# A change to a kernel

A Trainium2 kernel in Tile for eight cores. Each change is traced through the code before it is run; then its result is given, and at the end why.

## The inputs

From the reference program:

~~~python
D_MODEL = 2048
BATCH = 1
SEQ = 512
DEPTH = 1
N_META = 16
CHUNK = 64
N_HEADS_A = 8
HEAD_DIM_K = 128
HEAD_DIM_V = 128
QK_DIM = N_HEADS_A * HEAD_DIM_K
V_DIM = N_HEADS_A * HEAD_DIM_V
CONV_K = 4
POOL_WINDOWS = (2, 4, 8, 16)
N_POOL_GROUPS = 4
POOL_GROUP_DIM = 256
POOL_DIM = N_POOL_GROUPS * POOL_GROUP_DIM
FFN_DIM = -(-(8 * D_MODEL) // (3 * 256)) * 256
RMS_EPS = 1e-6
L2_EPS = 1e-6
IN_SIZES = (QK_DIM, QK_DIM, V_DIM, V_DIM, N_HEADS_A, N_HEADS_A, POOL_DIM, D_MODEL, D_MODEL)
IN_DIM = QK_DIM * 2 + V_DIM * 2 + N_HEADS_A * 2 + POOL_DIM + D_MODEL * 2
kernel_name = 'hybrid_gated_deltanet_multiscale_pool_block'
_drawn_inputs = setup_float32
def setup_float32(seed: int = 0) -> dict:
    key = jax.random.key(0)
    ks = jax.random.split(key, 20)
    f32 = jnp.float32
    nrm = lambda k, shape, scale: jax.random.normal(k, shape, f32) * scale
    gain = lambda k, shape: 1.0 + 0.02 * jax.random.normal(k, shape, f32)
    dt_init = jnp.exp(jax.random.uniform(ks[5], (DEPTH, N_HEADS_A), f32, np.log(1e-3), np.log(1e-1)))
    return {
        'x': nrm(ks[0], (BATCH, SEQ, D_MODEL), 1.0),
        'meta_tokens': nrm(ks[1], (N_META, D_MODEL), 1.0),
        'norm_mix_w': gain(ks[2], (DEPTH, D_MODEL)),
        'w_in': nrm(ks[3], (DEPTH, D_MODEL, IN_DIM), D_MODEL ** -0.5),
        'conv_w': nrm(ks[4], (DEPTH, CONV_K, 2 * QK_DIM + V_DIM), CONV_K ** -0.5),
        'a_log': jnp.log(jax.random.uniform(ks[6], (DEPTH, N_HEADS_A), f32, 1.0, 16.0)),
        'dt_bias': dt_init + jnp.log(-jnp.expm1(-dt_init)),
        'o_norm_w': gain(ks[7], (DEPTH, HEAD_DIM_V)),
        'w_proj_a': nrm(ks[8], (DEPTH, V_DIM, D_MODEL), V_DIM ** -0.5),
        'pool_w': nrm(ks[9], (DEPTH, N_POOL_GROUPS, POOL_GROUP_DIM, POOL_GROUP_DIM), POOL_GROUP_DIM ** -0.5),
        'pool_scale': gain(ks[10], (DEPTH, POOL_DIM)),
        'w_proj_b': nrm(ks[11], (DEPTH, POOL_DIM, D_MODEL), POOL_DIM ** -0.5),
        'w_out': nrm(ks[12], (DEPTH, D_MODEL, D_MODEL), D_MODEL ** -0.5),
        'norm_ffn_w': gain(ks[13], (DEPTH, D_MODEL)),
        'w_ffn_gate': nrm(ks[14], (DEPTH, D_MODEL, FFN_DIM), D_MODEL ** -0.5),
        'w_ffn_up': nrm(ks[15], (DEPTH, D_MODEL, FFN_DIM), D_MODEL ** -0.5),
        'w_ffn_down': nrm(ks[16], (DEPTH, FFN_DIM, D_MODEL), FFN_DIM ** -0.5),
        'norm_final_w': gain(ks[17], (D_MODEL,)),
    }
def setup_float32(seed=0):
    import zlib
    import numpy as np
    out = dict(_drawn_inputs(seed))
    spreads = {}
    factors = {'norm_mix_w': 3.821,
     'o_norm_w': 27.66,
     'pool_scale': 22.708,
     'norm_ffn_w': 14.935,
     'norm_final_w': 7.997}
    for name, (base, spread) in spreads.items():
        noise = np.random.default_rng([zlib.crc32(name.encode()), seed]).standard_normal(out[name].shape)
        drawn = base * np.exp(spread * noise) if base else spread * noise
        out[name] = __import__('jax').numpy.asarray(drawn.astype(out[name].dtype))
    for name, factor in factors.items():
        out[name] = (out[name] * factor).astype(out[name].dtype)
    return out
def setup_inputs():
    return {k: jnp.asarray(v).astype(jnp.bfloat16) for k, v in setup_float32(0).items()}
~~~

## The kernel

This version passes the check below. Parts that the changes do not touch are left out, as marked.

~~~python
import numpy as np
import ml_dtypes
import concourse.bass as bass
from concourse import mybir
BF = mybir.dt.bfloat16
F32 = mybir.dt.float32
OP = mybir.AluOpType
AF = mybir.ActivationFunctionType
ET = mybir.EngineType
GROUPS = [list(range(8))]
C3 = ("core_a", "core_b", "hbm")
def input_shard_spec():
# ... lines 13 to 27 left out
def _consts():
# ... lines 29 to 33 left out
    for l in range(7):
        b = 1 << l
        masks.append(((i // (2 * b) == j // (2 * b)) & ((i // b) % 2 == 1) & ((j // b) % 2 == 0)).astype(np.float32))
# ... lines 37 to 39 left out
    cb = np.stack([ident, np.ones((128, 128), np.float32)] + masks + [mt, ms], axis=1).astype(bf)
    cf = np.stack([up, mt, ms, ident, np.ones((128, 128), np.float32)], axis=1).astype(np.float32)
# ... lines 42 to 44 left out
    for g in range(4):
        win = 2 << g
        pw[g, :, 0] = ((s <= t) & (t - s < win)) / win - (s == t)
        pw[g, :, 1] = ((t + 128 - s) < win) / win
        sm = np.arange(16)[:, None]
        pw[g, :16, 2] = ((t + 16 - sm) < win) / win
    return cb, cf, pw.astype(bf)
def _spec():
    t = {}
    def a(name, shape, dt, b, d):
        t[name] = (shape, dt, b, d)
    a("cb", [11, 128], BF, 0, 9)
# ... lines 57 to 85 stand in the diff
    a("onw", [1], BF, 1, 5)
    a("adt", [2], BF, 0, 3)
    a("nfw", [2], BF, 1, 7)
    a("nff", [2], F32, 1, 7)
# ... lines 90 to 96 left out
    a("w_dt", [4, 256], BF, 7, 9)
    for n in "kqv":
        a("pre" + n, [531], BF, 0, 4)
    a("kT", [528], BF, 2, 5)
# ... lines 101 to 108 stand in the diff
    for n in ("af",):
        a(n, [2], F32, 1, 3)
    a("nega", [1], F32, 1, 3)
    for n in ("t1", "t2", "gg", "beta", "gc", "gl", "eg", "ekd", "egl", "beg", "nke", "r2", "br2", "rr"):
# ... lines 113 to 127 left out
    a("vb", [4, 128], BF, 3, 5)
    a("vbm", [128], BF, 3, 5)
# ... lines 130 to 134 left out
    for l in range(2):
        for g in range(2):
            a(f"RT{g}{l}", [2, 2, 128], BF, 4, 5)
            a(f"X{g}{l}", [2, 128], BF, 4, 4)
        a(f"RTm{l}", [2, 1, 16], BF, 4, 5)
        a(f"Xm{l}", [1, 16], BF, 4, 4)
# ... lines 141 to 151 stand in the diff
        a(f"S32{c}", [128], F32, 5, 5)
        a(f"Sb{c}", [128], BF, 5, 5)
        a(f"vn{c}", [128], BF, 5, 5)
    a("nw", [4, 128], BF, 5, 5)
    for h in range(2):
        a(f"so{h}", [256], BF, 5, 5)
# ... lines 158 to 164 stand in the diff
            a(f"mg{h}{ct}", [256], BF, 6, 7)
            a(f"mall{h}{ct}", [8, 256], BF, 5, 7)
            a(f"hw{h}{ct}", [256], BF, 7, 8)
            a(f"hall{h}{ct}", [8, 256], BF, 6, 8)
# ... lines 169 to 206 left out
def kernel(tc, ins, outs):
# ... lines 208 to 210 left out
    cb_d = nc.inline_tensor(cb_np, name="cbconst")
    cf_d = nc.inline_tensor(cf_np, name="cfconst")
    pw_d = nc.inline_tensor(pw_np, name="pwconst")
    V, S, P, G, SY = nc.vector, nc.scalar, nc.tensor, nc.gpsimd, nc.sync
# ... lines 215 to 222 left out
    ):
        tiles = {}
        def T(name, parts=128):
            if name not in tiles:
                shape, dt, b, d = spec[name]
                tiles[name] = pool.tile([parts] + shape, dt, offset=offs_[name], name="t_" + name)
            return tiles[name]
        def ps(shape, tag, dt=F32):
            nb = {"a": 3, "b": 2, "c": 2, "d": 1}[tag]
            return psum.tile(shape, dt, tag=tag, bufs=nb, name="ps" + tag)
        def mm(o, l, r, st, sp):
            return P.matmul(o, lhsT=l, rhs=r, start=st, stop=sp)
        def after(inst, dep):
            tc.add_manual_dep(inst.ins, dep.ins.name, SYNC, reason="queue order")
            return inst
# ... lines 238 to 346 stand in the diff
        t1, t2, gg, beta = T("t1"), T("t2"), T("gg"), T("beta")
        V.tensor_scalar(t1[:], ab[:, :, 1], af[:, 1:2], None, op0=OP.add)
        S.activation(t2[:], t1[:], AF.Abs)
        S.activation(t2[:], t2[:], AF.Exp, scale=-1.0)
        S.activation(t2[:], t2[:], AF.Ln, bias=1.0)
        V.scalar_tensor_tensor(t1[:], t1[:], 0.0, t2[:], op0=OP.max, op1=OP.add)
        V.tensor_scalar(gg[:], t1[:], nega[:], -1.0, op0=OP.mult, op1=OP.mult)
        S.activation(beta[:], ab[:, :, 0], AF.Exp, scale=-1.0)
        gB = T("gB")
# ... lines 356 to 364 stand in the diff
                r = mm(p[:], w[:, kt], hnk(kt), kt == 0, kt == 15)
            return r
# ... lines 367 to 372 stand in the diff
        pgb = ps([128, 4, 128], "c")
        for c in range(4):
            mm(pgb[:, c], gB[:, c], cf[:, 0], True, True)
        gc, gl = T("gc"), T("gl")
# ... lines 377 to 380 left out
        S.copy(gbs[:], pgb[:])
        dT, dS, dSm = T("dT"), T("dS"), T("dSm", 16)
        V.scalar_tensor_tensor(dSm[:], pgc[0:16, 128:144], gc[0:16, 4:5], cb[0:16, 10, 0:16], op0=OP.subtract, op1=OP.add)
        for c in range(4):
            V.scalar_tensor_tensor(dS[:, c], pgb[:, c], gc[:, c:c + 1], cb[:, 10], op0=OP.subtract, op1=OP.add)
        G.tensor_tensor(dT[:], gbs[:], gc[:, 0:4].unsqueeze(2).to_broadcast([128, 4, 128]), op=OP.subtract)
        G.tensor_tensor(dT[:], dT[:], cb[:, 9:10].to_broadcast([128, 4, 128]), op=OP.add)
        DS, DT, DSm, egb = T("DS"), T("DT"), T("DSm", 16), T("egb")
# ... lines 389 to 395 stand in the diff
        S.activation(DSm[:], dSm[:], AF.Exp, scale=-1.0)
        S.activation(DS[:], dS[:], AF.Exp, scale=-1.0)
# ... lines 398 to 409 stand in the diff
        part(pq, w_q, 0)
        kT, qT, vt, vm = T("kT"), T("qT"), T("vt"), T("vm", 16)
        pc = ps([128, 512], "b")
        for j in range(4):
            mm(pc[:], dg[:, 4 + j], pre["k"][:, 16 + j:528 + j], j == 0, j == 3)
        for j in range(4):
            mm(pmeta[:, 3], dg[:, 4 + j], pre["k"][:, j:16 + j], j == 0, j == 3)
        S.activation(kT[:, 0:16], pmeta[:, 3], AF.Silu)
        S.activation(kT[:, 16:528], pc[:], AF.Silu)
        for i in range(2):
            S.activation(tg[:, i], tg[:, i], AF.Tanh, scale=0.5)
        sk, sqq = T("sk"), T("sqq")
        V.tensor_tensor(sk[:], kT[:], kT[:], op=OP.mult)
        part(pq, w_q, 1)
        part(pq, w_q, 2)
        q_last = part(pq, w_q, 3)
# ... lines 426 to 428 left out
        after(SY.dma_start(out=poolw[:], in_=ins["pool_w"][0, 0].rearrange("(k p) n -> p k n", p=128)), q_last)
        SY.dma_start(out=pscale[:], in_=ins["pool_scale"][0].rearrange("(p o) -> p o", o=1))
        SY.dma_start(out=onw[:], in_=ins["o_norm_w"][0].rearrange("(p o) -> p o", o=1))
        SY.dma_start(out=nfw[:], in_=ins["norm_ffn_w"][0].rearrange("(k p) -> p k", p=128))
        SY.dma_start(out=wfin[:], in_=ins["norm_final_w"][:].partition_broadcast(128))
        w_a, w_b, w_o = T("w_a"), T("w_b"), T("w_o")
        SY.dma_start(out=w_b[:], in_=ins["w_proj_b"][0].rearrange("(k p) n -> p k n", p=128))
# ... lines 436 to 444 stand in the diff
        for c in range(4):
            mm(pgr[:, c], kx[c], kx[c], True, True)
        pgrm = ps([128, 512], "c")
        mm(pgrm[0:16, 0:16], kT[:, 0:16], kT[:, 0:16], True, True)
        for c in range(4):
            mm(pgrm[:, 16 + c:17 + c], sk[:, 16 + 128 * c:144 + 128 * c], ones[:, 0:1], True, True)
        mm(pgrm[0:16, 20:21], sk[:, 0:16], ones[:, 0:1], True, True)
        nke, r2, br2, rr = T("nke"), T("r2"), T("br2"), T("rr")
        G.memset(nke[:, 4:5], 1.0)
        V.tensor_scalar(nke[:, 0:4], pgrm[:, 16:20], 1e-6, None, op0=OP.add)
# ... lines 455 to 460 stand in the diff
        def offmask(l, eng):
            t = T(f"off{l % 4}")
            eng.tensor_tensor(t[:], A[:], cb[:, 2 + l:3 + l, :].to_broadcast([128, 4, 128]), op=OP.mult)
            return t
        def offmask_m(l):
            t = T(f"offm{l}", 16)
            G.tensor_tensor(t[:], Am[:].unsqueeze(1), cb[0:16, 2 + l:3 + l, 0:16], op=OP.mult)
            return t
# ... lines 469 to 490 stand in the diff
                    queue.pop(0)()
        def add(f, *a):
# ... lines 493 to 499 stand in the diff
                hold["cq"] = ps([128, 512], "a")
            mm(hold["cq"][:], dg[:, j], pre["q"][:, 16 + j:528 + j], j == 0, j == 3)
            if j == 3:
                S.activation(qT[:], hold["cq"][:], AF.Silu)
                V.scalar_tensor_tensor(sqq[:], qT[:], 16384e-6, qT[:], op0=OP.mult, op1=OP.mult)
                G.tensor_tensor(qd[:], qT[:], egb[:], op=OP.mult)
        def unit_v(kt):
            if kt == 0:
                hold["v"] = ps([128, 512], "a")
# ... lines 509 to 515 stand in the diff
                hold["cv"] = ps([128, 4, 128], "a")
            for j in range(4):
# ... lines 518 to 556 stand in the diff
            pzb = ps([128, 512], "a")
            for k in range(2):
                mm(pzb[:], poolw[:, k], pair[:, k], k == 0, k == 1)
            V.tensor_scalar(zb[:], pzb[:], psf[:], None, op0=OP.mult)
            cc.remote_dma_broadcast_einops(zball[:], zb[:], remote_sem=cc.sems[1], repeat="R p f -> S p R f")
            cc.wait_inc(cc.sems[1], 16, acquire=[zball[:]])
        def unit_z(kt):
            if kt == 0:
                hold["z"] = ps([128, 512], "a")
# ... lines 566 to 582 stand in the diff
            if r == 0:
                ybp[ct] = ps([128, 512], "a")
            mm(ybp[ct][:], w_b[:, r, 128 * ct:128 * ct + 128], zball[:, r], r == 0, r == 7)
        for kt in range(16):
            add(unit_v, kt)
            if kt == 4:
                add(evac_q)
        for j in range(4):
            add(conv_q, j)
        for kt in range(16):
# ... lines 593 to 610 stand in the diff
        def ibc(n, p):
            return cb[0:p, 0:1, 0:p].to_broadcast([p, n, p])
        def xstep(l, o, RT, n, p, tag, nm):
            px = ps([p, n, p], tag)
            for c in range(n):
                mm(px[:, c], o[c], cb[0:p, 0, 0:p] if l == 0 else RT[:, 0, c], True, True)
            X = T(f"X{nm}{l % 2}", p) if l else None
            if l:
                if p == 16:
                    V.tensor_copy(X[:], px[:])
                else:
                    S.copy(X[:], px[:])
            return px, X
        def rstep(l, o, RT, px, X, n, p, tag, nm, last):
# ... lines 625 to 631 left out
            for c in range(n):
                mm(pr[:, 0, c], RT[:, 1, c], X[:, c], True, True)
                if not last:
                    mm(pr[:, 1, c], X[:, c], RT[:, 1, c], True, True)
            V.tensor_tensor(new[:, 0:m], RT[:, 0:m], pr[:], op=OP.subtract)
            return new
        RT = [None, None]
        RTm = None
# ... lines 640 to 653 stand in the diff
                fill(2)
            if l >= 3:
                xm_ = xstep(l - 3, [offm[l - 3][:, 0]], RTm, 1, 16, "d", "m")
            for g in range(2):
                RT[g] = rstep(l, off[l][:, 2 * g:2 * g + 2], RT[g], xs[g][0], xs[g][1], 2, 128, "c", str(g), l == 6)
                fill(2)
            if l >= 3:
                RTm = rstep(l - 3, offm[l - 3][:], RTm, xm_[0], xm_[1], 1, 16, "d", "m", l == 6)
            if l + 3 < 7:
                off[l + 3] = offmask(l + 3, G)
            if l == 0:
                V.tensor_scalar(kdm[:], ptr[0:16, 4], ekd[0:16, 4:5], None, op0=OP.mult)
                V.tensor_tensor(kbg[:], ptr[:, 0:4], beg[:, 0:4].unsqueeze(2).to_broadcast([128, 4, 128]), op=OP.mult)
                V.tensor_tensor(kd[:], ptr[:, 0:4], ekd[:, 0:4].unsqueeze(2).to_broadcast([128, 4, 128]), op=OP.mult)
            if l == 4:
                ppt = ps([128, 4, 128], "b")
# ... lines 670 to 682 stand in the diff
            mm(pnw[:, c], kbg[:, c], Rf(c), True, True)
        pvm = ps([128, 512], "d")
        mm(pvm[0:16, 0:128], RTm[:, 0, 0], vbm[:], True, True)
        vnm = T("vnm", 16)
        V.tensor_copy(vnm[:], pvm[0:16, 0:128])
        V.tensor_scalar(nw[:], pnw[:], -1.0, None, op0=OP.mult)
        pS1 = ps([128, 128], "d")
        mm(pS1[:], kdm[:], vnm[:], True, True)
# ... lines 691 to 697 stand in the diff
            for cl in range(2):
                c = 2 * hf + cl
                pvn = ps([128, 128], "c")
                mm(pvn[:], Rf(c), vb[:, c], True, False)
# ... lines 702 to 705 left out
                fill(2)
                if c < 3:
# ... lines 708 to 710 left out
                    V.scalar_tensor_tensor(Sbn[:], S32[:], egl[:, c:c + 1], pSn[:], op0=OP.mult, op1=OP.add)
                    V.scalar_tensor_tensor(S32n[:], S32[:], egl[:, c:c + 1], pSn[:], op0=OP.mult, op1=OP.add)
                    Sb, S32 = Sbn, S32n
                mm(po[:, cl], vn[:], PT[:, c], False, True)
                fill(2)
            so, oz, lo, of = T(f"so{hf}"), T(f"oz{hf}"), T(f"lo{hf}"), T(f"of{hf}")
            pof = po[:].rearrange("p a b -> p (a b)")
            tk = slice(256 * hf, 256 * hf + 256)
            S.activation(so[:], pof, AF.Square)
            V.tensor_tensor(oz[:], pof, zw[:, tk], op=OP.mult)
            fill(3)
# ... lines 722 to 724 left out
            S.activation(lo[:], pso[:], AF.Ln, scale=1.0 / 128, bias=eq)
            S.activation(lo[:], lo[:], AF.Exp, scale=-0.5)
            V.tensor_tensor(of[:], oz[:], lo[:], op=OP.mult)
            cc.remote_dma_broadcast_einops(oall[hf][:], of[:], remote_sem=cc.sems[2 + hf], repeat="R p f -> S p R f")
# ... lines 729 to 735 stand in the diff
            S.activation(tg[:, i], tg[:, i], AF.Tanh, scale=0.5)
        for ct in range(2):
            for h in range(2):
                tk = slice(256 * h, 256 * h + 256)
                V.scalar_tensor_tensor(m2[h][:, ct], tg[:, 2 + ct, tk], 1.0, ybp[ct][:, tk], op0=OP.add, op1=OP.mult)
        xT = T("xT")
        ptx = ps([128, 2, 512], "b", BF)
        for r in range(8):
            for ct in range(2):
                P.transpose(ptx[:, ct, 64 * r:64 * r + 64], xg[:, r, 128 * ct:128 * ct + 128], cb[0:64, 0, 0:64])
# ... lines 746 to 751 left out
        cc3 = tc.collective(replica_groups=GROUPS, shared_outs=[t[:] for h in range(2) for t in mall[h]], sems=4,
                            stream="mrg")
        cc = cc3.__enter__()
        for hf in range(2):
            tk = slice(256 * hf, 256 * hf + 256)
            m1 = T(f"m1{hf}")
            for ct in range(2):
                mg = T(f"mg{hf}{ct}")
                pya = ps([128, 256], "a")
                for r in range(8):
                    mm(pya[:], w_a[:, r, 128 * ct:128 * ct + 128], oall[hf][:, r], r == 0, r == 7)
                V.scalar_tensor_tensor(m1[:, ct], tg[:, ct, tk], 1.0, pya[:], op0=OP.add, op1=OP.mult)
                V.tensor_tensor(mg[:], m1[:, ct], m2[hf][:, ct], op=OP.add)
                cc.remote_dma_broadcast_einops(mall[hf][ct][:], mg[:], remote_sem=cc.sems[2 * hf + ct],
                                               repeat="R p f -> S p R f")
        for hf in range(2):
            for ct in range(2):
                cc.wait_inc(cc.sems[2 * hf + ct], 16, acquire=[mall[hf][ct][:]])
        cc3.__exit__(None, None, None)
        gsrc = ins["w_ffn_gate"][0].rearrange("(k p) n -> p k n", p=128)
        usrc = ins["w_ffn_up"][0].rearrange("(k p) n -> p k n", p=128)
        w_gu = [T(f"w_gu{j}") for j in range(4)]
        chain = []
        def paced(inst, lag=2):
            if len(chain) >= lag:
                after(inst, chain[-lag])
            chain.append(inst)
        for j in range(4):
            k4 = slice(4 * j, 4 * j + 4)
            paced(SY.dma_start(out=w_gu[j][:, :, 0:704], in_=gsrc[:, k4]))
            paced(SY.dma_start(out=w_gu[j][:, :, 704:768], in_=usrc[:, k4, 640:704]))
            paced(SY.dma_start(out=w_gu[j][:, :, 768:1408], in_=usrc[:, k4, 0:640]))
        w_d, w_dt = T("w_d"), T("w_dt")
        h2b = [T(f"h2b{h}") for h in range(2)]
        cc4 = tc.collective(
            replica_groups=GROUPS,
            shared_outs=[t[:] for h in range(2) for t in hall[h]] + [t[:] for t in st]
            + [t[:] for h in range(2) for t in act[h]] + [t[:] for t in tail], sems=18, stream="ffn")
        cc = cc4.__enter__()
        def sumsq(hf):
            hs = T(f"hs{hf}")
            pst = ps([128, 2], "d")
            for t in range(2):
                for ct in range(2):
                    mm(pst[:, t:t + 1], hs[:, ct, 128 * t:128 * t + 128], cb[:, 1, 0:1], ct == 0, ct == 1)
            sst = T(f"sst{hf}")
            V.tensor_copy(sst[:], pst[:])
            cc.remote_dma_broadcast_einops(st[hf][:], sst[:], remote_sem=cc.sems[4 + hf], repeat="R p f -> S p R f")
            G.tensor_copy(h2b[hf][:], T(f"h2{hf}")[:])
        for hf in range(2):
            tk = slice(256 * hf, 256 * hf + 256)
            h2, hs = T(f"h2{hf}"), T(f"hs{hf}")
            for ct in range(2):
# ... lines 805 to 809 left out
                V.scalar_tensor_tensor(h2[:, ct], pw[:], 0.5, xT[:, ct, tk], op0=OP.mult, op1=OP.add)
                V.tensor_scalar(hw[:], h2[:, ct], nff[:, ct:ct + 1], None, op0=OP.mult)
                cc.remote_dma_broadcast_einops(hall[hf][ct][:], hw[:], remote_sem=cc.sems[2 * hf + ct],
                                               repeat="R p f -> S p R f")
                S.activation(hs[:, ct], h2[:, ct], AF.Square)
# ... lines 815 to 817 left out
        S.preload_act_table_set("natural_log_exp_and_others")
        for hf in range(2):
            for ct in range(2):
                cc.wait_inc(cc.sems[2 * hf + ct], 16, acquire=[hall[hf][ct][:]])
            cc.wait_inc(cc.sems[4 + hf], 16, acquire=[st[hf][:]])
        rbc = [T(f"rbc{h}") for h in range(2)]
        t2t = [T(f"tt{h}") for h in range(2)]
        def rstd(hf):
            rs, dgr = T(f"rs{hf}"), T(f"dgr{hf}")
            V.tensor_reduce(rs[:], st[hf][:].rearrange("p r t -> p t r"), axis=mybir.AxisListType.X, op=OP.add)
            S.activation(rs[:], rs[:], AF.Ln, scale=1.0 / 2048, bias=e6)
            S.activation(rs[:], rs[:], AF.Exp, scale=-0.5)
            for t in range(2):
                V.tensor_scalar(dgr[:, t], cf[:, 3], rs[:, t:t + 1], None, op0=OP.mult)
        def rstd2(hf):
            dgr = T(f"dgr{hf}")
            prb = ps([128, 2, 128], "d")
            for t in range(2):
                mm(prb[:, t], cf[:, 4], dgr[:, t], True, True)
            V.tensor_copy(rbc[hf][:], prb[:].rearrange("p a b -> p (a b)"))
        def wdload(dep):
            dsrc = ins["w_ffn_down"][0]
            for r in range(8):
                i = SY.dma_start(out=w_d[:, r], in_=dsrc[r * 704:r * 704 + 640, :].rearrange("(i p) n -> p i n", p=128))
                if r == 0:
                    after(i, dep)
            dtl = dsrc.rearrange("(r x) n -> x r n", x=704)
            SY.dma_start(out=w_dt[0:64], in_=dtl[640:704, 0::2, :])
            SY.dma_start(out=w_dt[64:128], in_=dtl[640:704, 1::2, :])
        korder = [2 * r + c for c in range(2) for r in range(8)]
        def gu(dst, hf, c0):
            for n, k in enumerate(korder):
                i = mm(dst, w_gu[k // 4][:, k % 4, c0:c0 + 128], hall[hf][k % 2][:, k // 2], n == 0, n == 15)
# ... lines 851 to 857 left out
        for hf in range(2):
            ptl = ps([128, 256], "a")
            tl_last = gu(ptl[:], hf, 640)
            if hf == 0:
# ... lines 862 to 864 left out
                S.preload_act_table_set("silu_and_others")
            gs, sg, us, ac = temps()
            V.tensor_tensor(gs[0:64], ptl[0:64], rbc[hf][0:64], op=OP.mult)
            S.activation(sg[0:64], gs[0:64], AF.Silu)
# ... lines 869 to 871 left out
            cc.remote_dma_broadcast_einops(tail[hf][:], ac[0:64, :], remote_sem=cc.sems[s0], repeat="R p f -> S p R f")
            for i in range(5):
# ... lines 874 to 878 left out
                if i == 2:
                    cc.wait_inc(cc.sems[s0], 16, acquire=[tail[hf][:]])
# ... lines 881 to 884 left out
                S.activation(sg[:], gs[:], AF.Silu)
                V.tensor_tensor(us[:], pg[:, 1], rbc[hf][:], op=OP.mult)
                V.tensor_tensor(ac[:], us[:], sg[:], op=OP.mult)
                cc.remote_dma_broadcast_einops(act[hf][i][:], ac[:], remote_sem=cc.sems[s0 + 1 + i],
                                               repeat="R p f -> S p R f")
        for hf in range(2):
            s0 = 6 + 6 * hf
            for i in range(5):
                cc.wait_inc(cc.sems[s0 + 1 + i], 16, acquire=[act[hf][i][:]])
        cc4.__exit__(None, None, None)
        S.preload_act_table_set("natural_log_exp_and_others")
        fal = [T(f"fal{i}") for i in range(4)]
        cc5 = tc.collective(replica_groups=GROUPS, shared_outs=[t[:] for t in fal], sems=4, stream="fin")
        cc = cc5.__enter__()
        def final(n):
            rf = T(f"rf{n}")
            V.tensor_reduce(rf[:], fal[n][:, :, 256:258].bitcast(F32).rearrange("p r t -> p t r"),
                            axis=mybir.AxisListType.X, op=OP.add)
            S.activation(rf[:], rf[:], AF.Ln, scale=1.0 / 2048, bias=e6)
            S.activation(rf[:], rf[:], AF.Exp, scale=-0.5)
            ot = T(f"ot{n % 2}")
            V.tensor_scalar(ot[:], fal[n][:, :, 0:256], rf[:], None, op0=OP.mult)
            SY.dma_start(out=out[0, 128 * n:128 * n + 128, :], in_=ot[:].rearrange("p r c -> p (r c)"))
        for hf in range(2):
            for t in range(2):
                tt = slice(128 * t, 128 * t + 128)
# ... lines 911 to 920 left out
                S.activation(fj[:], pd[:], AF.Square, accum_out=fs[:, 256:258].bitcast(F32))
                V.tensor_tensor(fs[:, 0:256], pd[:], wfin[:], op=OP.mult)
                cc.remote_dma_broadcast_einops(fal[n][:].bitcast(F32), fs[:].bitcast(F32), remote_sem=cc.sems[n],
                                               repeat="R p f -> S p R f")
                cc.wait_inc(cc.sems[n], 16, acquire=[fal[n][:]])
# ... lines 926 to 928 left out
        cc5.__exit__(None, None, None)
~~~

## The check

Each version is built for the chip and then run in the instruction-level simulator with its race detector on. The run must end, and the outputs must be finite and agree with the reference within bounds. A version can fail by a data race, a semaphore race, a deadlock, NaN or inf, wrong values, a read of memory that it has not written, or a refusal by the build. The simulator fills memory that was never written with NaN and refuses most reads of bytes that still belong to an earlier tile. Tile gives a tile its slot at its first write; tiles of one tag take their slots in the order in which the code first writes them, while other ready work may be reordered; a deadlock over slots is found when the kernel is built.

## Change 1, to the kernel above

~~~diff
--- before.py
+++ after.py
@@ -57,29 +57,34 @@
     a("cf", [5, 128], F32, 0, 8)
     a("epst", [4], F32, 0, 9)
     a("xm", [2048], BF, 0, 3)
-    a("sq", [2048], BF, 0, 0)
-    a("ss", [4], F32, 0, 0)
-    a("wn", [16], BF, 0, 0)
+    a("sq", [2048], BF, 0, 1)
+    a("ss", [4], F32, 0, 1)
+    a("wn", [16], BF, 0, 1)
     a("warm", [512], BF, 0, 1)
     a("wnr", [128], BF, 0, 0)
-    a("w_ab", [16, 16], BF, 0, 1)
-    a("diag", [80], BF, 0, 0)
+    a("of32", [128], F32, 0, 1)
+    a("diagf", [64], F32, 0, 1)
+    a("rsb", [64], F32, 0, 1)
+    a("rbx", [8, 64], F32, 0, 5)
+    a("rt", [4], F32, 0, 3)
+    a("zr", [512], BF, 4, 4)
+    a("diag", [16], BF, 0, 1)
     a("hm", [16, 16], BF, 0, 4)
     for j in range(4):
         a(f"hx{j}", [4, 64], BF, 0, 1)
         a(f"hn{j}", [8, 4, 64], BF, 0, 5)
-        a(f"hc{j}", [4, 8, 64], BF, 1, 4)
+        a(f"hc{j}", [4, 8, 64], BF, 1, 2)
     a("xg", [8, 256], BF, 0, 4)
     a("w_k", [16, 128], BF, 0, 2)
     a("w_q", [16, 128], BF, 0, 2)
     a("w_v", [16, 128], BF, 0, 4)
-    a("w_vp", [16, 128], BF, 0, 4)
+    a("w_vp", [16, 144], BF, 0, 2)
     a("cw", [3, 4], BF, 0, 4)
     a("dg", [12, 128], BF, 1, 4)
     a("w_z", [16, 128], BF, 1, 4)
     a("w_g0", [16, 256], BF, 0, 1)
     a("w_g1", [16, 256], BF, 2, 5)
-    a("pwc", [3, 128], BF, 0, 4)
+    a("pwc", [3, 128], BF, 0, 3)
     a("poolw", [2, 128], BF, 1, 5)
     a("pscale", [1], BF, 1, 5)
     a("psf", [1], F32, 1, 5)
@@ -101,8 +106,8 @@
     a("qT", [512], BF, 2, 5)
     a("vt", [4, 128], BF, 2, 5)
     a("vm", [128], BF, 2, 5)
-    a("pS", [4, 128], BF, 2, 5)
-    a("pm", [128], BF, 2, 5)
+    a("pS", [4, 128], BF, 1, 3)
+    a("pm", [128], BF, 1, 3)
     a("ab", [5, 2], F32, 0, 3)
     a("sk", [528], BF, 2, 3)
     a("sqq", [512], BF, 2, 5)
@@ -141,11 +146,11 @@
     a("zs", [512], BF, 3, 4)
     a("zw", [512], BF, 3, 5)
     a("tg", [4, 512], BF, 1, 6)
-    a("pooled", [512], BF, 4, 5)
-    a("pall", [8, 512], BF, 4, 5)
+    a("pooled", [512], BF, 2, 4)
+    a("pall", [8, 512], BF, 2, 4)
     a("pair", [2, 512], BF, 4, 5)
     a("zb", [512], BF, 4, 5)
-    a("zball", [8, 512], BF, 4, 6)
+    a("zball", [8, 512], BF, 2, 6)
     a("xT", [2, 512], BF, 4, 7)
     a("vnm", [128], BF, 5, 5)
     for c in range(5):
@@ -158,7 +163,7 @@
         a(f"oz{h}", [256], F32, 5, 5)
         a(f"lo{h}", [256], F32, 5, 5)
         a(f"of{h}", [256], BF, 5, 6)
-        a(f"oall{h}", [8, 256], BF, 4, 6)
+        a(f"oall{h}", [8, 256], BF, 2, 6)
         a(f"m1{h}", [2, 256], F32, 6, 6)
         a(f"m2{h}", [2, 256], F32, 5, 6)
         for ct in range(2):
@@ -238,109 +243,132 @@
         xm = T("xm", 80)
         cb, cf, wn = T("cb"), T("cf"), T("wn")
         ident, ones = cb[:, 0, :], cb[:, 1, :]
-        sq, ss, diag, hm, xg = T("sq", 80), T("ss", 80), T("diag", 80), T("hm"), T("xg", 64)
+        sq, ss, hm, xg = T("sq", 80), T("ss", 80), T("hm"), T("xg", 64)
+        diag, diagf, rsb, rbx, of32 = T("diag", 80), T("diagf", 64), T("rsb"), T("rbx"), T("of32", 64)
         hx = [T(f"hx{j}") for j in range(4)]
         hn = [T(f"hn{j}") for j in range(4)]
         SY.dma_start(out=xm[0:64], in_=ins["x"][0])
-        SY.dma_start(out=xm[64:80], in_=ins["meta_tokens"][:, :])
+        cc1 = tc.collective(replica_groups=GROUPS, shared_outs=[t[:] for t in hn] + [xg[:], rbx[:]], sems=6, stream="hn")
+        cc = cc1.__enter__()
+        wnr = T("wnr", 16)
+        S.dma_start(out=cb[:, 0:2], in_=cb_d[:, 0:2, :])
+        S.dma_start(out=wnr[:], in_=ins["norm_mix_w"][0].rearrange("(k p) -> k p", p=128))
         S.preload_act_table_set("natural_log_exp_and_others")
         warm = T("warm")
         V.memset(warm[:], 0.0)
-        cc1 = tc.collective(replica_groups=GROUPS, shared_outs=[t[:] for t in hn] + [xg[:]], sems=5, stream="hn")
-        cc = cc1.__enter__()
         def warmup(n):
             pwm = ps([128, 512], "b")
             for _ in range(n):
                 mm(pwm[:], warm[:, 0:128], warm[:], True, True)
-        warmup(6)
-        wnr = T("wnr", 16)
-        S.dma_start(out=cb[:, 0:2], in_=cb_d[:, 0:2, :])
-        S.dma_start(out=wnr[:], in_=ins["norm_mix_w"][0].rearrange("(k p) -> k p", p=128))
+        pid = SY.partition_id()
+        vpid = V.partition_id()
         win = ins["w_in"][0].rearrange("(k p) n -> p k n", p=128)
-        w_ab = T("w_ab")
-        S.dma_start(out=w_ab[:], in_=win[:, :, 4096:4112])
-        pid = SY.partition_id()
+        def wload(dst, col, n, ks=slice(0, 16)):
+            return SY.dma_start(out=dst, in_=win[:, ks, bass.ds(pid * n + col, n)])
+        w_g = [T("w_g0"), T("w_g1")]
+        wload(w_g[0][:, 0:8], 5136, 256, slice(0, 8))
+        SY.dma_start(out=xm[64:80], in_=ins["meta_tokens"][:, :])
+        epst = T("epst")
+        for i, v in enumerate([1e-6, 1.28e-10, 1.0]):
+            G.memset(epst[:, i:i + 1], v)
+        G.memset(of32[:], 1.0)
+        e6, eq, e1 = epst[:, 0:1], epst[:, 1:2], epst[:, 2:3]
         gpid = G.partition_id()
-        vpid = V.partition_id()
-        def wload(dst, col, n):
-            return SY.dma_start(out=dst, in_=win[:, :, bass.ds(pid * n + col, n)])
-        w_g = [T("w_g0"), T("w_g1")]
-        wload(w_g[0][:], 5136, 256)
-        cw = T("cw")
-        for s in range(3):
-            SY.dma_start(
-                out=cw[:, s], in_=ins["conv_w"][0][:, bass.ds(pid * 128 + s * 1024, 128)].rearrange("j c -> c j"))
-        epst = T("epst")
-        for i, v in enumerate([1e-6, 1.28e-10]):
-            G.memset(epst[:, i:i + 1], v)
-        e6, eq = epst[:, 0:1], epst[:, 1:2]
         pre = {}
         for nm in "kqv":
             pre[nm] = T("pre" + nm)
             G.memset(pre[nm][:, 0:3], 0.0)
         ab = T("ab")
         G.memset(ab[:], 0.0)
+        warmup(6)
         pwn = ps([128, 16], "d", BF)
         P.transpose(pwn[:], wnr[:], cb[0:16, 0, 0:16])
-        warmup(4)
-        S.activation(sq[:, 0:1100], xm[:, 0:1100], AF.Square, accum_out=ss[:, 0:1])
-        V.scalar_tensor_tensor(sq[:, 1100:2048], xm[:, 1100:2048], 1.0, xm[:, 1100:2048], op0=OP.mult, op1=OP.mult,
-                               accum_out=ss[:, 1:2])
         V.tensor_copy(wn[:], pwn[:])
-        V.tensor_tensor(ss[:, 2:3], ss[:, 0:1], ss[:, 1:2], op=OP.add)
-        S.activation(ss[:, 3:4], ss[:, 2:3], AF.Ln, scale=1.0 / 2048, bias=e6[0:80])
-        S.activation(ss[:, 3:4], ss[:, 3:4], AF.Exp, scale=-0.5)
-        V.tensor_scalar(diag[:], cb[0:80, 0, 0:80], ss[:, 3:4], None, op0=OP.mult)
+        S.activation(sq[0:64], xm[0:64], AF.Square, accum_out=ss[0:64, 0:1])
+        S.activation(ss[0:64, 1:2], ss[0:64, 0:1], AF.Ln, scale=1.0 / 2048, bias=e6[0:64])
+        S.activation(ss[0:64, 1:2], ss[0:64, 1:2], AF.Exp, scale=-0.5)
         hx_i = []
         for j in range(4):
-            pt = ps([128, 4, 80], "a")
+            pt = ps([128, 4, 64], "a", BF)
             for k in range(4):
-                mm(pt[:, k], xm[:, (4 * j + k) * 128:(4 * j + k + 1) * 128], diag[:], True, True)
+                P.transpose(pt[:, k], xm[0:64, (4 * j + k) * 128:(4 * j + k + 1) * 128], cb[0:64, 0, 0:64])
             wv = wn[:, 4 * j:4 * j + 4].unsqueeze(2)
-            hx_i.append(V.tensor_tensor(hx[j][:], pt[:, :, 0:64], wv.to_broadcast([128, 4, 64]), op=OP.mult))
-            V.tensor_tensor(hm[:, 4 * j:4 * j + 4], pt[:, :, 64:80], wv.to_broadcast([128, 4, 16]), op=OP.mult)
+            hx_i.append(V.tensor_tensor(hx[j][:], pt[:], wv.to_broadcast([128, 4, 64]), op=OP.mult))
             cc.remote_dma_broadcast_einops(
                 hn[j][:].rearrange("p r k t -> p r (k t)"), hx[j][:].rearrange("p k t -> p (k t)"),
                 remote_sem=cc.sems[j], repeat="R p f -> S p R f")
+        V.tensor_scalar(diagf[:], cb[0:64, 0, 0:64], ss[0:64, 1:2], None, op0=OP.mult)
+        prs = ps([128, 64], "c")
+        mm(prs[:], of32[:], diagf[:], True, True)
+        V.tensor_copy(rsb[:], prs[:])
+        cc.remote_dma_broadcast_einops(rbx[:], rsb[:], remote_sem=cc.sems[5], repeat="R p f -> S p R f")
         warmup(4)
         for j in range(4):
             cc.wait_inc(cc.sems[j], 16, acquire=[hn[j][:]])
+        cc.wait_inc(cc.sems[5], 16, acquire=[rbx[:]])
+        rb = rbx[:].rearrange("p r t -> p (r t)")
+        S.activation(sq[64:80], xm[64:80], AF.Square, accum_out=ss[64:80, 0:1])
+        S.activation(ss[64:80, 1:2], ss[64:80, 0:1], AF.Ln, scale=1.0 / 2048, bias=e6[64:80])
+        S.activation(ss[64:80, 1:2], ss[64:80, 1:2], AF.Exp, scale=-0.5)
+        V.tensor_scalar(diag[64:80], cb[64:80, 0, 64:80], ss[64:80, 1:2], None, op0=OP.mult)
         def hnk(kt):
             return hn[kt // 4][:, :, kt % 4, :]
         w_k, w_q, w_v, w_vp, w_z = T("w_k"), T("w_q"), T("w_v"), T("w_vp"), T("w_z")
-        adt, pwc = T("adt"), T("pwc")
-        after(SY.dma_start(out=cf[:, 0:1], in_=cf_d[:, 0:1, :]), hx_i[2])
+        adt, pwc, cw = T("adt"), T("pwc"), T("cw")
+        after(wload(w_g[0][:, 8:16], 5136, 256, slice(8, 16)), hx_i[1])
+        for s in range(3):
+            i = SY.dma_start(
+                out=cw[:, s], in_=ins["conv_w"][0][:, bass.ds(pid * 128 + s * 1024, 128)].rearrange("j c -> c j"))
+            if s == 0:
+                after(i, hx_i[3])
+        SY.dma_start(out=w_vp[:, :, 128:144], in_=win[:, :, 4096:4112])
+        wload(w_vp[:, :, 0:128], 4112, 128)
+        SY.dma_start(out=cf[:, 0:1], in_=cf_d[:, 0:1, :])
         SY.dma_start(out=adt[:, 0:1], in_=ins["a_log"][0:1, :].partition_broadcast(128).rearrange("p a b -> p (a b)"))
         SY.dma_start(out=adt[:, 1:2], in_=ins["dt_bias"][0:1, :].partition_broadcast(128).rearrange("p a b -> p (a b)"))
         wload(w_k[:], 1024, 128)
         SY.dma_start(out=cb[:, 2:11], in_=cb_d[:, 2:11, :])
+        SY.dma_start(out=pwc[:], in_=pw_d[bass.ds(pid // 2, 1)].rearrange("o p a b -> (o p) a b"))
         wload(w_q[:], 0, 128)
         wload(w_v[:], 2048, 128)
-        wload(w_vp[:], 4112, 128)
-        SY.dma_start(out=pwc[:], in_=pw_d[bass.ds(pid // 2, 1)].rearrange("o p a b -> (o p) a b"))
         hc = [T(f"hc{j}") for j in range(4)]
         tg = T("tg")
         dg = T("dg")
         def mkdg(s):
             for j in range(4):
                 V.tensor_scalar(dg[:, s * 4 + j], ident, cw[:, s, j:j + 1], None, op0=OP.mult)
-        pab = ps([128, 4, 5, 16], "b")
         pga = [ps([128, 512], "a"), ps([128, 512], "a")]
         for j in range(4):
+            for i in range(2):
+                for kt in range(4 * j, 4 * j + 4):
+                    mm(pga[i][:], w_g[0][:, kt, 128 * i:128 * i + 128], hnk(kt), kt == 0, kt == 15)
             V.tensor_copy(hc[j][:], hn[j][:].rearrange("p r k t -> p k r t"))
-            for kt in range(4 * j, 4 * j + 4):
-                mm(pga[0][:], w_g[0][:, kt, 0:128], hnk(kt), kt == 0, kt == 15)
-            for c in range(4):
-                for kt in range(4 * j, 4 * j + 4):
-                    stt = hc[kt // 4][:, kt % 4, 2 * c:2 * c + 2].rearrange("p r t -> p (r t)")
-                    mm(pab[:, j, c], stt, w_ab[:, kt], kt % 4 == 0, kt % 4 == 3)
-            for kt in range(4 * j, 4 * j + 4):
-                mm(pab[0:16, j, 4], hm[:, kt], w_ab[:, kt], kt % 4 == 0, kt % 4 == 3)
-            mkdg((1, 0, 2, 3)[j]) if j < 3 else None
-        V.tensor_reduce(ab[:, 0:4], pab[:, :, 0:4, bass.ds(vpid, 2, step=8)].rearrange("p j c t -> p c t j"),
-                        axis=mybir.AxisListType.X, op=OP.add)
-        V.tensor_reduce(ab[0:16, 4:5], pab[0:16, :, 4:5, bass.ds(vpid, 2, step=8)].rearrange("p j c t -> p c t j"),
-                        axis=mybir.AxisListType.X, op=OP.add)
+        pmt = ps([128, 16, 16], "d")
+        for kt in range(16):
+            mm(pmt[:, kt], xm[64:80, kt * 128:kt * 128 + 128], diag[64:80], True, True)
+        V.tensor_tensor(hm[:], pmt[:], wn[:].unsqueeze(2).to_broadcast([128, 16, 16]), op=OP.mult)
+        rt = T("rt")
+        prt = ps([128, 4], "c")
+        for c in range(4):
+            mm(prt[:, c:c + 1], rb[0:1, 128 * c:128 * c + 128], e1[0:1], True, True)
+        V.tensor_copy(rt[:], prt[:])
+        for i in range(2):
+            V.tensor_tensor(tg[:, i], pga[i][:], rb, op=OP.mult)
+        pS, pm = T("pS"), T("pm", 16)
+        pps = [ps([128, 2, 144], "b"), ps([128, 2, 144], "b")]
+        for c in range(4):
+            for kt in range(16):
+                stt = hc[kt // 4][:, kt % 4, 2 * c:2 * c + 2].rearrange("p r t -> p (r t)")
+                mm(pps[c // 2][:, c % 2], stt, w_vp[:, kt], kt == 0, kt == 15)
+            V.tensor_scalar(ab[:, c], pps[c // 2][:, c % 2, bass.ds(vpid + 128, 2, step=8)], rt[:, c:c + 1], None, op0=OP.mult)
+            V.tensor_scalar(pS[:, c], pps[c // 2][:, c % 2, 0:128], rt[:, c:c + 1], None, op0=OP.mult)
+        ppm = ps([16, 144], "d")
+        for kt in range(16):
+            mm(ppm[:], hm[:, kt], w_vp[:, kt], kt == 0, kt == 15)
+        V.tensor_copy(ab[0:16, 4], ppm[:, bass.ds(vpid + 128, 2, step=8)])
+        V.tensor_copy(pm[:], ppm[:, 0:128])
+        for s in (1, 0, 2):
+            mkdg(s)
         af, nega = T("af"), T("nega")
         V.tensor_copy(af[:], adt[:])
         S.activation(nega[:], af[:, 0:1], AF.Exp)
@@ -356,9 +384,6 @@
         V.tensor_copy(gB[:], gg[:].unsqueeze(2).to_broadcast([128, 5, 128]))
         V.tensor_scalar(beta[:], beta[:], 1.0, None, op0=OP.add)
         V.reciprocal(beta[:], beta[:])
-        for kt in range(16):
-            mm(pga[1][:], w_g[0][:, kt, 128:256], hnk(kt), kt == 0, kt == 15)
-        V.tensor_copy(tg[:, 0], pga[0][:])
         pmeta = ps([128, 5, 16], "d")
         def part(p, w, j):
             for kt in range(4 * j, 4 * j + 4):
@@ -367,6 +392,9 @@
         def meta(i, w):
             for kt in range(16):
                 mm(pmeta[:, i], w[:, kt], hm[:, kt], kt == 0, kt == 15)
+        pk = ps([128, 512], "a")
+        for j in range(2):
+            part(pk, w_k, j)
         pgc = ps([128, 512], "c")
         mm(pgc[:, 0:5], cf[:, 0], gg[:], True, True)
         mm(pgc[:, 128:144], gB[0:16, 4], cf[0:16, 0, 0:16], True, True)
@@ -389,7 +417,6 @@
         eg, ekd, egl, beg = T("eg"), T("ekd"), T("egl"), T("beg")
         V.tensor_tensor(ekd[:], gl[:], gc[:], op=OP.subtract)
         V.tensor_scalar(ekd[:], ekd[:], 0.0, None, op0=OP.min)
-        V.tensor_copy(tg[:, 1], pga[1][:])
         S.activation(egb[:], gbs[:].rearrange("p c t -> p (c t)"), AF.Exp)
         S.activation(eg[:], gc[:], AF.Exp)
         S.activation(egl[:], gl[:], AF.Exp)
@@ -398,12 +425,29 @@
         S.activation(ekd[:], ekd[:], AF.Exp)
         S.activation(DT[:], dT[:], AF.Exp)
         S.preload_act_table_set("silu_and_others")
-        pk = ps([128, 512], "a")
-        for j in range(4):
-            k_last = part(pk, w_k, j)
+        part(pk, w_k, 2)
+        ppo = ps([128, 512], "b")
+        for c in range(4):
+            mm(ppo[:, 128 * c:128 * c + 128], pS[:, c], pwc[:, 0], True, False)
+            if c == 0:
+                mm(ppo[:, 0:128], pm[:], pwc[0:16, 2], False, True)
+            else:
+                mm(ppo[:, 128 * c:128 * c + 128], pS[:, c - 1], pwc[:, 1], False, True)
+        k_last = part(pk, w_k, 3)
         meta(0, w_k)
-        V.tensor_copy(pre["k"][:, 19:531], pk[:])
+        V.tensor_tensor(pre["k"][:, 19:531], pk[:], rb, op=OP.mult)
         V.tensor_copy(pre["k"][:, 3:19], pmeta[:, 0])
+        pooled, pall, zball = T("pooled"), T("pall"), T("zball")
+        oall = [T("oall0"), T("oall1")]
+        V.tensor_copy(pooled[:], ppo[:])
+        cc.remote_dma_broadcast_einops(xg[:], xm[0:64, :], remote_sem=cc.sems[4], rearrange="R p (S c) -> S p R c")
+        cc.wait_inc(cc.sems[4], 16, acquire=[xg[:]])
+        cc1.__exit__(None, None, None)
+        cc2 = tc.collective(replica_groups=GROUPS, shared_outs=[pall[:], zball[:], oall[0][:], oall[1][:]],
+                            sems=4, stream="mid")
+        cc = cc2.__enter__()
+        cc.remote_dma_broadcast_einops(pall[:], pooled[:], remote_sem=cc.sems[0], repeat="R p f -> S p R f")
+        cc.wait_inc(cc.sems[0], 16, acquire=[pall[:]])
         after(wload(w_z[:], 3072, 128), k_last)
         wload(w_g[1][:], 5136 + 2048, 256)
         pq = ps([128, 512], "a")
@@ -436,9 +480,6 @@
         SY.dma_start(out=w_a[:], in_=ins["w_proj_a"][0].rearrange("(k p) n -> p k n", p=128))
         SY.dma_start(out=w_o[:], in_=ins["w_out"][0].rearrange("(k p) n -> p k n", p=128))
         SY.dma_start(out=cf[:, 3:5], in_=cf_d[:, 3:5, :])
-        cc.remote_dma_broadcast_einops(xg[:], xm[0:64, :], remote_sem=cc.sems[4], rearrange="R p (S c) -> S p R c")
-        cc.wait_inc(cc.sems[4], 16, acquire=[xg[:]])
-        cc1.__exit__(None, None, None)
         A, Am = T("A"), T("Am", 16)
         kx = [kT[:, 16 + 128 * c:144 + 128 * c] for c in range(4)]
         pgr = ps([128, 4, 128], "b")
@@ -455,6 +496,10 @@
         V.tensor_scalar(nke[0:16, 4:5], pgrm[0:16, 20:21], 1e-6, None, op0=OP.add)
         V.reciprocal(r2[:], nke[:])
         V.tensor_tensor(br2[:], r2[:], beta[:], op=OP.mult)
+        S.preload_act_table_set("natural_log_exp_and_others")
+        S.activation(rr[:], nke[:], AF.Ln)
+        S.activation(rr[:], rr[:], AF.Exp, scale=-0.5)
+        S.preload_act_table_set("silu_and_others")
         for c in range(4):
             V.scalar_tensor_tensor(A[:, c], pgr[:, c], br2[:, c:c + 1], DS[:, c], op0=OP.mult, op1=OP.mult)
         V.scalar_tensor_tensor(Am[:], pgrm[0:16, 0:16], br2[0:16, 4:5], DSm[:], op0=OP.mult, op1=OP.mult)
@@ -469,22 +514,19 @@
         off = [offmask(0, V), offmask(1, V), offmask(2, G)] + [None] * 4
         offm = [offmask_m(l) for l in range(4)]
         V.tensor_tensor(beg[:], br2[:], eg[:], op=OP.mult)
+        V.tensor_tensor(rr[:], rr[:], beta[:], op=OP.mult)
         ptr = ps([128, 5, 128], "a", BF)
         for c in range(4):
             P.transpose(ptr[:, c], kx[c], ident)
         P.transpose(ptr[0:16, 4], kT[:, 0:16], ident)
         kbg, kd, kdm, vb, vbm = T("kbg"), T("kd"), T("kdm", 16), T("vb"), T("vbm", 16)
-        zs, zw = T("zs"), T("zw")
-        pS, pm = T("pS"), T("pm", 16)
-        pooled, pall, zball = T("pooled"), T("pall"), T("zball")
+        zr, zs, zw = T("zr"), T("zs"), T("zw")
         pair, zb = T("pair"), T("zb")
-        oall = [T("oall0"), T("oall1")]
         PT, qd = T("PT"), T("qd")
         m2 = [T("m20"), T("m21")]
         queue = []
         table = ["silu"]
         raw = []
-        ccm = []
         def fill(n):
             for _ in range(n):
                 if queue:
@@ -493,7 +535,7 @@
             queue.append(lambda: f(*a))
         hold = {}
         def evac_q():
-            V.tensor_copy(pre["q"][:, 19:531], pq[:])
+            V.tensor_tensor(pre["q"][:, 19:531], pq[:], rb, op=OP.mult)
             V.tensor_copy(pre["q"][:, 3:19], pmeta[:, 1])
         def conv_q(j):
             if j == 0:
@@ -509,7 +551,7 @@
             mm(hold["v"][:], w_v[:, kt], hnk(kt), kt == 0, kt == 15)
             if kt == 15:
                 meta(2, w_v)
-                S.copy(pre["v"][:, 19:531], hold["v"][:])
+                V.tensor_tensor(pre["v"][:, 19:531], hold["v"][:], rb, op=OP.mult)
                 V.tensor_copy(pre["v"][:, 3:19], pmeta[:, 2])
         def conv_v(c):
             if c == 0:
@@ -518,39 +560,14 @@
                 mm(hold["cv"][:, c], pre["v"][:, 16 + 128 * c + j:144 + 128 * c + j], dg[:, 8 + j], j == 0, j == 3)
             if c == 3:
                 S.activation(vt[:], hold["cv"][:], AF.Silu)
-        def unit_p(c, q4):
-            if q4 == 0 and c == 0:
-                hold["p"] = ps([128, 4, 128], "a")
-            for kt in range(4 * q4, 4 * q4 + 4):
-                stt = hc[kt // 4][:, kt % 4, 2 * c:2 * c + 2].rearrange("p r t -> p (r t)")
-                mm(hold["p"][:, c], stt, w_vp[:, kt], kt == 0, kt == 15)
-            if q4 == 3 and c == 3:
-                S.copy(pS[:], hold["p"][:])
-        def unit_m(h):
-            if h == 0:
-                hold["m"] = ps([128, 512], "a")
-            for kt in range(8 * h, 8 * h + 8):
-                mm(hold["m"][0:16, 0:128], hm[:, kt], w_vp[:, kt], kt == 0, kt == 15)
-            if h == 1:
-                V.tensor_copy(pm[:], hold["m"][0:16, 0:128])
-        def unit_pool():
-            ppo = ps([128, 512], "a")
-            for c in range(4):
-                mm(ppo[:, 128 * c:128 * c + 128], pS[:, c], pwc[:, 0], True, False)
-                if c == 0:
-                    mm(ppo[:, 0:128], pm[:], pwc[0:16, 2], False, True)
-                else:
-                    mm(ppo[:, 128 * c:128 * c + 128], pS[:, c - 1], pwc[:, 1], False, True)
-            S.copy(pooled[:], ppo[:])
-            cc2 = tc.collective(replica_groups=GROUPS, shared_outs=[pall[:], zball[:], oall[0][:], oall[1][:]],
-                                sems=4, stream="mid")
-            ccm.append(cc2)
-            cc = cc2.__enter__()
-            ccm.append(cc)
-            cc.remote_dma_broadcast_einops(pall[:], pooled[:], remote_sem=cc.sems[0], repeat="R p f -> S p R f")
-            cc.wait_inc(cc.sems[0], 16, acquire=[pall[:]])
+                V.tensor_tensor(vb[:], vt[:], rr[:, 0:4].unsqueeze(2).to_broadcast([128, 4, 128]), op=OP.mult)
+        def unit_vm():
+            pvm = ps([128, 512], "a")
+            for j in range(4):
+                mm(pvm[0:16, 0:128], pre["v"][:, j:16 + j], dg[:, 8 + j], j == 0, j == 3)
+            S.activation(vm[:], pvm[0:16, 0:128], AF.Silu)
+            V.tensor_scalar(vbm[:], vm[:], rr[0:16, 4:5], None, op0=OP.mult)
         def unit_zb():
-            cc = ccm[1]
             G.tensor_copy(pair[:], pall[:, bass.ds((gpid // 2) * 2, 2), :])
             V.tensor_copy(psf[:], pscale[:])
             V.tensor_copy(nff[:], nfw[:])
@@ -566,17 +583,18 @@
             mm(hold["z"][:], w_z[:, kt], hnk(kt), kt == 0, kt == 15)
             if kt == 15:
                 assert table[0] == "silu"
-                S.activation(zs[:], hold["z"][:], AF.Silu)
+                V.tensor_tensor(zr[:], hold["z"][:], rb, op=OP.mult)
+                S.activation(zs[:], zr[:], AF.Silu)
                 V.tensor_scalar(zw[:], zs[:], onw[:], None, op0=OP.mult)
         def unit_g(i, kt):
             if kt == 0:
                 hold["g"] = ps([128, 512], "a")
             mm(hold["g"][:], w_g[1][:, kt, 128 * i:128 * i + 128], hnk(kt), kt == 0, kt == 15)
             if kt == 15:
+                V.tensor_tensor(tg[:, 2 + i], hold["g"][:], rb, op=OP.mult)
                 if table[0] == "silu":
-                    S.activation(tg[:, 2 + i], hold["g"][:], AF.Tanh, scale=0.5)
+                    S.activation(tg[:, 2 + i], tg[:, 2 + i], AF.Tanh, scale=0.5)
                 else:
-                    V.tensor_copy(tg[:, 2 + i], hold["g"][:])
                     raw.append(2 + i)
         ybp = {}
         def unit_y(ct, r):
@@ -593,18 +611,12 @@
             add(unit_z, kt)
             if kt % 4 == 3:
                 add(conv_v, kt // 4)
-        for c in range(4):
-            for q4 in range(4):
-                add(unit_p, c, q4)
-        add(unit_m, 0)
-        add(unit_m, 1)
+            if kt == 4:
+                add(unit_zb)
+        add(unit_vm)
         for i in range(2):
             for kt in range(16):
                 add(unit_g, i, kt)
-                if i == 0 and kt == 2:
-                    add(unit_pool)
-                if i == 1 and kt == 10:
-                    add(unit_zb)
         for ct in range(2):
             for r in range(8):
                 add(unit_y, ct, r)
@@ -640,14 +652,6 @@
         fill(8)
         for l in range(7):
             xs = []
-            if l == 5:
-                S.preload_act_table_set("natural_log_exp_and_others")
-                table[0] = "exp"
-                S.activation(rr[:], nke[:], AF.Ln)
-                S.activation(rr[:], rr[:], AF.Exp, scale=-0.5)
-                V.tensor_tensor(rr[:], rr[:], beta[:], op=OP.mult)
-                V.tensor_scalar(vbm[:], vm[:], rr[0:16, 4:5], None, op0=OP.mult)
-                V.tensor_tensor(vb[:], vt[:], rr[:, 0:4].unsqueeze(2).to_broadcast([128, 4, 128]), op=OP.mult)
             for g in range(2):
                 o = off[l][:, 2 * g:2 * g + 2]
                 xs.append(xstep(l, [o[:, 0], o[:, 1]], RT[g], 2, 128, "b", str(g)))
@@ -670,13 +674,9 @@
                 for c in range(4):
                     mm(ppt[:, c], kx[c], qT[:, 128 * c:128 * c + 128], True, True)
                 V.tensor_tensor(PT[:], ppt[:], DT[:], op=OP.mult)
-                while "cv" not in hold or "z" not in hold or len(queue) > 77:
-                    fill(1)
-                hold["m"] = ps([128, 512], "a")
-                for j in range(4):
-                    mm(hold["m"][0:16, 128:256], pre["v"][:, j:16 + j], dg[:, 8 + j], j == 0, j == 3)
-                S.activation(vm[:], hold["m"][0:16, 128:256], AF.Silu)
         Rf = lambda c: RT[c // 2][:, 0, c % 2]
+        S.preload_act_table_set("natural_log_exp_and_others")
+        table[0] = "exp"
         nw = T("nw")
         pnw = ps([128, 4, 128], "b")
         for c in range(4):
@@ -691,7 +691,6 @@
         S32, Sb = T("S320"), T("Sb0")
         V.tensor_copy(Sb[:], pS1[:])
         V.tensor_copy(S32[:], pS1[:])
-        cc = ccm[1]
         fill(3)
         for hf in range(2):
             po = ps([128, 2, 128], "b")
@@ -729,7 +728,7 @@
             fill(4)
         for hf in range(2):
             cc.wait_inc(cc.sems[2 + hf], 16, acquire=[oall[hf][:]])
-        ccm[0].__exit__(None, None, None)
+        cc2.__exit__(None, None, None)
         S.preload_act_table_set("silu_and_others")
         fill(1000)
         for i in raw:
~~~

### Trace

1. Hunks in order.
- Spec: `w_ab` goes. `of32`, `diagf`, `rsb`, `rbx`, `rt`, `zr` arrive. `w_vp` widens to `[16, 144]`. Shorter lives for `hc`, `w_vp`, `pwc`, `pS`; `pooled`, `pall`, `zball`, `oall` are born at 2.
- Head: raw `xm` is transposed (tag "a", BF), scaled by `wn` and broadcast; the row scale goes by itself through `rsb` into `rbx` on `sems[5]`. Meta tokens use `diag[64:80]` and `pmt` (tag "d").
- Projections: `pps` (tag "b"), `ppm` (tag "d"), `prt` (tag "c") give `ab`, `pS`, `pm`.
- `pk` is split around the gate arithmetic; `ppo` (tag "b") feeds `pooled`; `cc1` exits and `cc2` enters here.
- `rr` is computed beside `nke`; `vb` moves to `conv_v`, `vbm` to `unit_vm`.
- Queue: `unit_p`, `unit_m`, `unit_pool` go; `unit_zb` moves up, `unit_vm` is added. The block at `l == 5` and the `while` at `l == 4` go.

2. Is the deferred scale the same arithmetic? `hn` holds x·wn. The column order of `hnk(kt)` is (r, t), 8 × 64 = 512, and `rb` is `rbx` flattened as (r t), so column 64r+t matches. `prs` sums 64 rows of `diagf` against ones, so each partition holds rs[t]. Every token-wide consumer multiplies by `rb`: `tg[:, i]`, `pre["k"]`, `evac_q`, `unit_v`, `zr`, `unit_g`. The token-major `pps` uses `rt[:, c:c + 1]`, with `prt[p, c] = rb[0, 128c+p]`; chunk c takes r = 2c, 2c+1, the same tokens. Meta columns are scaled inside `hm` by `diag`, and are copied unscaled. No consumer is missed or scaled twice.

3. Operands and first writers. `e1` is `epst[:, 2:3]`, set by the third memset value, 1.0. `cb[:, 0:2]` is loaded before `diagf` and `diag`. `pmt` contracts `xm[64:80]` with `diag[64:80]`: both operands start at partition 64, K = 16, output `[128, 16]`; 16 × 16 × 4 = 1024 bytes fit a bank. Only rows 64 to 79 of `diag` are written, and only those are read. `pt` is BF, 64 elements per run, even and word aligned, as the Trainium skill's PSUM page wants of a two-byte transpose. Each new Vector instruction has at most one PSUM input, since `rb`, `rt` and `wn` are in SBUF.

4. Does the dynamic slice stay inside? `bass.ds(vpid + 128, 2, step=8)` picks 128+vpid and 136+vpid; for vpid = 7 these are 135 and 143, the last column of 144. Columns 128 to 143 come from `win[:, :, 4096:4112]`, the old `w_ab` range. `ab[:, c]` receives both columns in the old order.

5. PSUM groups. In `pps[0]`, c = 0 runs kt 0 to 15, then c = 1 starts in the same bank. The start clears written-bits and leaves data (PSUM page), and group 0 is finished. The Vector reads of group 0 and the PE writes of group 1 share a bank, but within one tile Tile serializes two engines. `pga[0]` and `pga[1]` interleave in two different tiles, so neither start can clear the other's bits. `pk` is open while `ppo`, `pgc` and `pgb` run, all in other tags.

6. Slots. Tag "d" has one: `pwn` (read into `wn`), `pmt` (read into `hm`), `ppm` (read into `ab`, `pm`), then `pmeta`; each last read is written before the next first write. `pmeta` ends at queue item 17, before the "d" tiles of l = 3. Tag "a" has three: `pq`, `ptr`, `hold["v"]`. `conv_q(0)`, item 18, needs a slot; `evac_q`, item 6, freed that of `pq`. `hold["z"]` comes at item 22, after `hold["v"]` ended at 17. At item 28 `z`, `cv` and `pzb` are live: exactly three, with `cq` finished at 21. `unit_vm` follows the last reads of `z` and `cv`.

7. Without the `while`, are queue results ready? Count: 17 for v with `evac_q`, 4 `conv_q` (21), 16 z + 4 `conv_v` + `unit_zb` (42), `unit_vm` 43, g 44 to 75, y 76 to 91. Printed fills: 8, then 8 per l. After l = 0: 16; at the end of l = 3: 40; after l = 6: 64. `qT`, item 21, precedes `ppt` in l = 4. `vb` (42) and `vbm` (43) precede `pvm` and `pvn` after the loop. `zw` is made before `oz`. The z assertion holds, since `table[0]` becomes "exp" only after 64 items. Gate 0 ends at 59 under silu; gate 1 ends at 75, appends 3 to `raw`, and gets its Tanh after `fill(1000)`. Left-out fills could only bring items forward; none shows.

8. Is `rr` ready when `conv_v(3)` reads it? `V.tensor_tensor(rr[:], rr[:], beta[:], op=OP.mult)` stands before the queue runs. All 128 rows of column 4 exist: memset 1.0, then rows 0 to 15 replaced. The set returns to silu after the two activations.

9. Semaphores. `cc1` now has six. Sems 0 to 3, 5 and 4 each get one broadcast and one wait of 16 before `cc1.__exit__`. `cc2` has four: 0 for `pall`, 1 for `zball`, 2 and 3 for `oall`, each used once. Does `unit_zb` find the right `cc` now that `ccm[1]` is gone? The closure reads the kernel's `cc`, which is that of `cc2` from its entry until `cc3.__enter__()`. The send of `pooled` precedes the wait for `pall`, so no core waits for `pall` before sending.

10. Lifetimes against use. `hc` and `w_vp` end in the `pps` and `ppm` loops; `pS`, `pm`, `pwc` end at `ppo`; `pall` is last read at item 28, inside the solve; `zr` at z15, about item 41, also inside. `rbx` is last read at item 75 or earlier than the merge, beside `hn`, which carries the same death 5. `wn`, `diag`, `hx`, `rsb` end before the first tile born at 2 is written.

11. One loose entry: `a("xg", [8, 256], BF, 0, 4)`, yet `P.transpose(ptx..., xg[:, r, ...])` comes after tiles born at 5 such as `nw`. If the offset code laid one of those over `xg`, its write would wait for a release that comes only later. That entry is unchanged, but offsets may move with the new sizes. The deciding offset lines are left out, so nothing printed establishes an overlap; it remains a residual risk.

12. Space. Phase 2 gains `pooled` 1 KiB, `pall` 8, `zball` 8, `oall` 8 and `rbx` 2, and later phases lose `hc`, 16. The full total cannot be formed from printed lines.

13. Weighing: arithmetic, slots, queue counts and semaphores close. The riskiest new access is the read of `vbm` in `pvm` without the old forced drain; 64 printed pops against item 43 close it. The `xg` entry and the full total of step 12 stay open. The forecast is that the version passes.

Verdict before the run: it passes the check (chance of passing: 82 in 100).

### Result

The version passed the check.

## Why change 1 passed

A near version deadlocked:

~~~text
concourse.bass_interp.DeadlockException: Deadlock detected!
Tile t_hc0_238 (needed by I-254, InstTensorCopy from kernel.py::345) is waiting for a slot of tag 'offset=29184 bytes=4096 bufs=1 align_bytes=32' of pool 'sb' (bufs=1); live tiles on the bytes of that tag's free slots: t_wn_105.
If tiles on the same bytes must be live at the same time, give one of them other bytes, for example with offset= or a larger ring window.
Core 0, ins I-263, InstTensorCopy from kernel.py::345 deadlocked waiting for instruction I-254, InstTensorCopy from kernel.py::345 to start in instruction I-263
[cut]
~~~

From that version to this one:

~~~diff
--- before.py
+++ after.py
@@ -58,7 +58,7 @@
     a("epst", [4], F32, 0, 9)
     a("xm", [2048], BF, 0, 3)
-    a("sq", [2048], BF, 0, 0)
-    a("ss", [4], F32, 0, 0)
-    a("wn", [16], BF, 0, 0)
+    a("sq", [2048], BF, 0, 1)
+    a("ss", [4], F32, 0, 1)
+    a("wn", [16], BF, 0, 1)
     a("warm", [512], BF, 0, 1)
     a("wnr", [128], BF, 0, 0)
@@ -69,5 +69,5 @@
     a("rt", [4], F32, 0, 3)
     a("zr", [512], BF, 4, 4)
-    a("diag", [16], BF, 0, 0)
+    a("diag", [16], BF, 0, 1)
     a("hm", [16, 16], BF, 0, 4)
     for j in range(4):
~~~

It holds because the lifetime entries follow the moved reads. Before the change, the last read of `wn` was the `hm` write inside the `hx` loop, before any `hc` copy, so `wn` at (0, 0) could share bytes with `hc` born at 1. The change moves that read to `V.tensor_tensor(hm[:], pmt[:], wn[:]...`, after `V.tensor_copy(hc[j][:], ...)` in the code. The line that keeps this right is `a("wn", [16], BF, 0, 1)`: its interval now meets that of `hc`, born at 1.

The near version kept `a("wn", [16], BF, 0, 0)`. Its message says `t_hc0_238`, needed by I-254, waits for the slot at offset 29184, 4096 bytes, where `t_wn_105` is live. An `hc` tile is 4 × 8 × 64 × 2 = 4096 bytes. `wn` is released only after all its accessors, the later `hm` multiply among them. That multiply is the only printed access of `wn` after the copies, and it is a Vector instruction written behind them, whose written order the kernel's `tc.manual_schedule()` keeps, so neither proceeds; I-263, from the same line 345 as I-254, waits for I-254 to start.

The rule comes from the message and the check: tiles live together need different bytes, and a slot deadlock is found at build. The near version therefore gave no program.

On a chip. No chip run of this version is shown, and a pass in the simulator leaves that open.

The trace in hindsight. The forecast was right, but no step tested the place where the near version broke. Step 1 omits that `wn`, `sq`, `ss` and `diag` move from death 0 to death 1. Step 10 compares `wn` only with "the first tile born at 2", while the competitor is `hc`, born at 1 and written before the last `wn` read. That statement is incomplete, not shown false.

Step 13 calls `vbm` the riskiest new access; its count recounts, item 43 of 64 printed pops.

Steps 11 and 12 rested on left-out offset lines. The pass settles that this layout builds with `xg` still at death 4, and that the space fits; it does not show where `xg` lies.

To carry over. When a change moves a tile's last read past the first write of another tile, check that the hand-written birth and death entries of the two now overlap, so that they do not share bytes.
